# A change to a kernel

A Trainium2 kernel in raw Bass. Each change is traced through the code before it is run; then its result is given, and at the end why.

## The inputs

From the reference program:

~~~python
D_MODEL = 1024
BATCH = 1
SEQ = 512
DEPTH = 2
DEC_BATCH = 8
DEC_SEQ = 1
PAST_LEN = 2048
PAGE_SIZE = 128
PLE_DIM = 256
N_MIXERS = 2
N_A = (DEPTH + 1) // 2
N_B = DEPTH // 2
EPS = 1e-6
ML_HEADS = 4
ML_DV = D_MODEL // ML_HEADS
ML_DK = ML_DV // 2
ML_CHUNK = 64
ML_HK = ML_HEADS * ML_DK
ML_IN = 2 * ML_HK + 2 * D_MODEL + 2 * ML_HEADS
FORGET_BIAS = 3.0
SW_HEADS = 16
SW_KV_HEADS = 4
SW_HD = D_MODEL // SW_HEADS
SW_GROUP = SW_HEADS // SW_KV_HEADS
WINDOW = 128
SW_BLOCK = WINDOW
SW_IN = (SW_HEADS + 2 * SW_KV_HEADS) * SW_HD
ROPE_THETA = 10000.0
D_FF = 2816
CONV_W = 3
kernel_name = "hybrid_mlstm_swa_convffn_decode_step"
_drawn_inputs = setup_inputs
def setup_inputs(seed: int = 0) -> dict:
    key = jax.random.key(seed)
    ks = iter(jax.random.split(key, 32))
    def nrm(shape, scale=1.0):
        return jax.random.normal(next(ks), shape, jnp.float32) * scale
    nbuf = min(WINDOW, PAST_LEN)
    D = D_MODEL
    return {
        "x_prompt": nrm((BATCH, SEQ, D)),
        "x_sample": nrm((DEC_BATCH, DEC_SEQ, D)),
        "p_prompt": nrm((DEPTH, BATCH, SEQ, PLE_DIM)),
        "p_sample": nrm((DEPTH, DEC_BATCH, DEC_SEQ, PLE_DIM)),
        "state_mlstm_C": nrm((N_A, DEC_BATCH, ML_HEADS, ML_DK, ML_DV)),
        "state_mlstm_n": nrm((N_A, DEC_BATCH, ML_HEADS, ML_DK)),
        "state_mlstm_m": nrm((N_A, DEC_BATCH, ML_HEADS)),
        "cache_swa_k": nrm((N_B, DEC_BATCH, nbuf, SW_KV_HEADS, SW_HD)),
        "cache_swa_v": nrm((N_B, DEC_BATCH, nbuf, SW_KV_HEADS, SW_HD)),
        "state_conv": nrm((DEPTH, DEC_BATCH, CONV_W - 1, 2 * D_FF)),
        "g_pre_mix": 1.0 + nrm((DEPTH, D), 0.02),
        "g_post_mix": 1.0 + nrm((DEPTH, D), 0.02),
        "g_pre_ffn": 1.0 + nrm((DEPTH, D), 0.02),
        "g_post_ffn": 1.0 + nrm((DEPTH, D), 0.02),
        "g_ple": 1.0 + nrm((DEPTH, D), 0.02),
        "ml_w_in": nrm((N_A, D, ML_IN), D ** -0.5),
        "ml_b_gate": nrm((N_A, 2 * ML_HEADS), 0.1) + jnp.repeat(jnp.array([0.0, FORGET_BIAS], jnp.float32), ML_HEADS),
        "ml_w_out": nrm((N_A, D, D), D ** -0.5),
        "sw_w_in": nrm((N_B, D, SW_IN), D ** -0.5),
        "sw_sinks": nrm((N_B, SW_HEADS), 0.5),
        "sw_w_out": nrm((N_B, SW_HEADS * SW_HD, D), (SW_HEADS * SW_HD) ** -0.5),
        "ffn_w_up": nrm((DEPTH, D, 2 * D_FF), D ** -0.5),
        "ffn_conv_w": nrm((DEPTH, CONV_W, 2 * D_FF), CONV_W ** -0.5),
        "ffn_conv_b": nrm((DEPTH, 2 * D_FF), 0.02),
        "ffn_w_down": nrm((DEPTH, D_FF, D), D_FF ** -0.5),
        "ple_w_proj": nrm((DEPTH, PLE_DIM, D), PLE_DIM ** -0.5),
        "ple_w_gate": nrm((DEPTH, D, D), D ** -0.5),
    }
def setup_inputs(seed=0):
    import zlib
    import numpy as np
    out = dict(_drawn_inputs(seed))
    spreads = {}
    factors = {'g_post_ffn': 3.377, 'g_ple': 200.0, 'sw_sinks': 8.0}
    for name, (base, spread) in spreads.items():
        noise = np.random.default_rng([zlib.crc32(name.encode()), seed]).standard_normal(out[name].shape)
        drawn = base * np.exp(spread * noise) if base else spread * noise
        out[name] = __import__('jax').numpy.asarray(drawn.astype(out[name].dtype))
    for name, factor in factors.items():
        out[name] = (out[name] * factor).astype(out[name].dtype)
    return out
~~~

## The kernel

This version passes the check below. Parts that the changes do not touch are left out, as marked.

~~~python
from contextlib import ExitStack
import concourse.bass as bass
from concourse import mybir
F32 = mybir.dt.float32
F32R = mybir.dt.float32r
BF16 = mybir.dt.bfloat16
ALU = mybir.AluOpType
ACT = mybir.ActivationFunctionType
AXX = mybir.AxisListType.X
P = 128
D = 1024
KT = D // P
SEQ, DEC = 512, 8
T = SEQ + DEC
HT = T // 2
NL = 2
EPS = 1e-6
NH, DV = 4, 256
DK_SCALE = float(P) ** -0.5
NB = SEQ // P
HD = 64
NKV, NG = 4, 4
NQ = NKV * NG
QK_SCALE = float(HD) ** -0.5
PAST, WINDOW, THETA = 2048, 128, 10000.0
# ... lines 26 to 31 left out
NEG = -1.0e30
# ... lines 33 to 39 stand in the diff
          ("qkv", 12, KT), ("sout", KT, KT),
          ("up1", UP, KT), ("down1", 2 * KT, DKH), ("pw1", 2, KT), ("ple1", KT, KT)]
# ... lines 42 to 44 left out
CHUNK0, SLOT, USED, BEFORE = {}, {}, {}, {}
NRING, NEXTRA = 3, 5
# ... lines 47 to 52 stand in the diff
    CHUNK0[_s] = _c
# ... lines 54 to 64 left out
        SLOT[_c], BEFORE[_c] = _slot, _last.get(_slot)
# ... lines 66 to 68 left out
READ0, YREAD0, ACC0, SUM, MA0 = {}, {}, {}, {}, {}
_r = _y = _a = _n = _m = 0
for _s in ORDER:
    READ0[_s], YREAD0[_s], ACC0[_s], MA0[_s] = _r, _y, _a, _m
# ... lines 73 to 81 left out
        _a += 1 + KT
# ... lines 83 to 90 stand in the diff
        ("sout", 0): 7, ("sout", 1): 8, ("down1", 0): 9, ("down1", 1): 10}
PREROOT = {(s, q): 2 * i + q + 1 for i, s in enumerate(("up0", "ple0", "up1", "ple1")) for q in range(2)}
POST = {"up0": "mout", "ple0": "down0", "up1": "sout", "ple1": "down1"}
G_PRE_MIX, G_POST_MIX, G_PRE_FFN, G_POST_FFN, G_PLE = range(5)
# ... lines 95 to 99 left out
SSTEP = 40
# ... lines 101 to 104 left out
        self.eng, self.sem, self.n = eng, sem, 0
# ... lines 106 to 108 left out
    def link(self, ins):
        self.did(ins)
        self.eng.wait_ge(self.sem, self.n)
def build(nc, g):
    with ExitStack() as ctx:
        def at(name, shape, offset, dt=F32):
            return nc.alloc_sbuf_tensor_at(name, shape, dt, offset=offset)
        def size(shape, width=4):
            n = width
            for s in shape[1:]:
                n *= s
            return (n + 31) // 32 * 32
        class Region:
            def __init__(self, start):
                self.top = start
            def __call__(self, name, shape, dt=F32):
                t = at(name, shape, self.top, dt)
                self.top += size(shape, 2 if dt == BF16 else 4)
                assert self.top <= nc.sbuf_usable_end, (name, self.top - nc.sbuf_usable_end)
                return t
        def sem(name):
            return ctx.enter_context(nc.semaphore(name))
        def psum(name, shape):
            return ctx.enter_context(nc.psum_tensor(name, shape, F32))
        sb = Region((nc.sbuf_base + 31) // 32 * 32)
        h = sb("h", [P, KT, T])
        xH_at = sb.top
        xH = sb("xH", [P, KT, T], F32R)
        xL_at = sb.top
        xL = sb("xL", [P, KT, T], F32R)
        blocks = [KMAX] * NRING + [KT] * NEXTRA
        wH, wL, raw = [], [], []
# ... lines 141 to 153 left out
        rstd = sb("rstd", [P, T])
# ... lines 155 to 163 stand in the diff
        taps = sb("taps", [P, 2, 4])
        sst = sb("sst", [P, 8])
# ... lines 166 to 204 left out
        prob_end = ml.top + size([P, 2, 1280])
# ... lines 206 to 213 stand in the diff
        qmask = ml("qmask", [P, 2, NH, DEC])
# ... lines 215 to 227 left out
        mout = ml("mout", [NH, 1 + DEC])
# ... lines 229 to 239 left out
        sw = Region(low_at)
        vs = sw("vs", [P, 2, T])
# ... lines 242 to 251 stand in the diff
        assert sw.top <= after_px
        sw = Region(after_px)
# ... lines 254 to 260 left out
        kc = sw("kc", [P, DEC, 2, WINDOW + 1])
# ... lines 262 to 272 left out
        sm = sw("sm", [P, 2, 2, 4])
        assert sw.top <= vc_at
        sp = u[:, 0, 2:3 + WINDOW]
# ... lines 276 to 279 left out
        sums = psum("sums", [P, 2, 512])
        side = psum("side", [P, 2, 512])
        s_const, s_x, s_gain, s_gb = sem("const_in"), sem("x_in"), sem("gain_in"), sem("gate_bias_in")
        s_raw = [sem(f"weights_in{k}") for k in range(NRING + NEXTRA)]
# ... lines 284 to 290 stand in the diff
        s_psum, s_psumr = sem("pre_squares_by_group"), sem("pre_squares_by_group_read")
        s_raw0, s_high0, s_low0 = sem("first_weights_in"), sem("first_weights_high"), sem("first_weights_low")
        s_mm, s_read = sem("chunk_done"), sem("tile_read")
        s_eps, s_h = sem("eps_set"), sem("embedding_added")
        s_xh, s_xr, s_sq, s_squ = sem("x_high"), sem("x_ready"), sem("squared"), sem("squares_summed")
# ... lines 296 to 327 left out
                                               sem("sample_scores"), sem("sample_shift"), sem("sample_exp"))
# ... lines 329 to 337 stand in the diff
            return slice(q * HT, (q + 1) * HT)
# ... lines 339 to 346 left out
        def bank(stage, c):
            if stage[:2] == "up":
                return side if c == 2 else tile[c % 2 if c < SPLIT else (c + 1) % 2]
            if stage[:4] == "down":
                return tile[(c + 1) % 2]
            if stage[:3] == "ple":
                return side if c == 2 else tile[(c + 1) % 2 if c < SPLIT else c % 2]
            if stage == "kv":
                return (tile[0], tile[1], side, sums)[c] if c < SPLIT + 1 else tile[c % 2]
            if stage == "qkv" and c == 0:
                return side
            return tile[c % 2]
# ... lines 359 to 368 left out
        def soft_of(gi):
            return (soft_early if gi < BESIDE else soft_late)[:, gi % 2]
        def softT_of(gi):
            return (softT_early if gi < BESIDE else softT_late)[:, gi % 2]
        def sample_block(b, G):
            at0 = NQ + (2 * b + G) * SSTEP - NQ * (b % 2) - NQ // 2 * G
# ... lines 375 to 388 stand in the diff
            sp.dma_start(raw[0][:, KT // 2 * P:KT * P], g.weights["kv"][0, :, KT // 2 * P:KT * P]).then_inc(s_raw[0], 16)
            sp.dma_start(h[:, 3:5, :], g.x[:, 3:5, :]).then_inc(s_x_mid, 16)
            sp.dma_start(h[:, 5:KT, :], g.x[:, 5:KT, :]).then_inc(s_x_rest, 16)
            sp.dma_start(raw[1][:, 0:KT * P], g.weights["kv"][1]).then_inc(s_raw[1], 16)
            def load(stage, k):
                c = CHUNK0[stage] + k
                if BEFORE[c] is not None:
                    sp.wait_ge(s_mm, BEFORE[c] + 1)
# ... lines 397 to 484 left out
        def diagonal(eng, n):
            eng.tensor_tensor(cg[:, 0:SEQ].rearrange("p (b t) -> p b t", b=NB), causal.unsqueeze(1).to_broadcast([P, NB, P]),
                              mspread[n].rearrange("p (b t) -> p b t", b=NB), ALU.subtract).then_inc(s_diag, 1)
        def gated_low(eng, k):
            eng.tensor_tensor(xL[:, k, :], o_tile(k), xH[:, k, :].bitcast(F32), ALU.subtract).then_inc(s_xr, 1)
        @block.gpsimd
# ... lines 491 to 500 stand in the diff
# ... lines 501 to 587 left out
        def _(act):
            chain = Chain(act, s_act)
            def high(stage, k):
                c = CHUNK0[stage] + k
                j, n = SLOT[c], depth(c) * P
                act.wait_ge(s_raw[j], 16 * USED[c])
                nc.scalar.activation(wH[j][:, 0:n], raw[j][:, 0:n], ACT.Copy).then_inc(s_high, 1)
# ... lines 595 to 630 left out
            def first_high(half):
# ... lines 632 to 638 stand in the diff
# ... lines 639 to 657 left out
            nc.scalar.activation(gpart[:], side[:, 0, 0:HT], ACT.Copy).then_inc(s_gpart, 1)
            high("kv", 3)
            act.wait_ge(s_squ, KT)
            nc.scalar.activation(halves(rstd[:]), sums[:, :, 0:HT], ACT.Sqrt, bias=eps[:, 0:1],
# ... lines 662 to 672 stand in the diff
            nc.scalar.activation(srow[:], srow[:], ACT.Exp).then_inc(s_rexp, 1)
# ... lines 674 to 685 left out
            def turn_read(i):
                act.wait_ge(s_turn, i + 1)
                nc.scalar.activation(turned_to(i)[0], side[:, 1, :].rearrange("p (b c) -> p b c", b=NB),
                                     ACT.Copy).then_inc(s_tra, 1)
# ... lines 690 to 698 left out
            def x_high(n):
                act.wait_ge(s_afin, n + 2)
                for k in (2 * n, 2 * n + 1):
                    nc.scalar.activation(xH[:, k, :], o_tile(k), ACT.Copy).then_inc(s_xh, 1)
# ... lines 703 to 893 left out
            def exps(gi):
# ... lines 895 to 926 stand in the diff
                if c == 4:
                    act.wait_ge(s_satt, 1)
                    nc.scalar.activation(xH[:, :, SEQ:T], att[:, :, SEQ:T], ACT.Copy).then_inc(s_xh, 1)
            for c in range(COUNT["qkv"]):
                g = c - FIRST
                if g > 0:
                    turn_read(g - 1)
# ... lines 934 to 940 stand in the diff
                if c == 0:
# ... lines 942 to 954 stand in the diff
                    rotate_part(LASTQ, 0)
                    rotate_part(LASTQ, 1)
# ... lines 957 to 975 stand in the diff
        def _(pe):
            def product(c, w, x, k, out, first, last):
                wh, wl = (t[SLOT[c]][:, w * P:w * P + P] for t in (wH, wL))
# ... lines 979 to 990 left out
            def weights_ready(c):
                pe.wait_ge(s_low, c + 1)
# ... lines 993 to 1037 left out
            X = (xH, xL)
            def gate_parts(k):
                for q in range(2):
                    j = 2 * (k % 2) + q
# ... lines 1042 to 1065 stand in the diff
                for k in range(k0, k1):
                    if c == 0:
                        pe.wait_ge(s_xr, k + 1)
                    mm = product(c, k, X, k, bank("kv", c), k == 0, k == KT - 1)
                if k1 == KT:
                    mm.then_inc(s_mm, 1)
            pe.wait_ge(s_wg, 1)
            pe.wait_ge(s_x, 16)
# ... lines 1074 to 1087 stand in the diff
                for k in range(KT):
# ... lines 1089 to 1098 left out
            mm.then_inc(s_squ, KT)
# ... lines 1100 to 1112 stand in the diff
            def turn_tile(i):
# ... lines 1114 to 1246 left out
            def mixer_units(stage, q, between):
                for k0 in range(KT):
# ... lines 1249 to 1253 left out
                    if q == 0:
# ... lines 1255 to 1267 stand in the diff
                    mm.then_inc(s_mm if q else s_ma, 1)
# ... lines 1269 to 1398 left out
            def turn_values():
# ... lines 1400 to 1406 left out
                for i in range(2):
                    mm = nc.tensor.transpose(sums[0:DEC, 0, i * P:i * P + P], vs[:, i, SEQ:T], ident)
# ... lines 1409 to 1422 stand in the diff
                        m = 2 * n + e
                        k0 = max(HD * m - P, 0)
                        at0 = 1 if e == 0 and n > 0 else 0
                        nc.tensor.matmul(banks[half][:, e, at0 + 2 * HD - HD * m + k0:at0 + 3 * HD], queries[r, gp, m * P:m * P + P],
                                         qk[r, gp // 2, k0:HD * m + HD], start=e == 0, stop=False,
                                         skip_group_check=True)
                for half in range(2):
                    added = bandB[:, 2 * gp + half, :, :, :]
                    if n == 0:
                        nc.tensor.matmul(banks[half][:, 0, HD:2 * HD], spreadB[:], maskedB[:],
                                         start=False, stop=False, skip_group_check=True)
                        mm = nc.tensor.matmul(banks[half][:, :, 2 * HD:3 * HD + 1], spreadB[:],
                                              added[:, 1, 1, :].unsqueeze(1).to_broadcast([P, 2, HD + 1]),
                                              start=False, stop=True, skip_group_check=True)
                    else:
                        mm = nc.tensor.matmul(banks[half].rearrange("p c (b s) -> p c b s", b=2)[:, :, :, 0:HD + 1],
# ... lines 1439 to 1454 stand in the diff
                        mm = nc.tensor.transpose(side[:, half, P:2 * P], earlier[:, P:2 * P], ident)
                    else:
                        nc.tensor.transpose(side[:, half, 0:P], earlier[:, 1:1 + P], ident)
                        nc.tensor.matmul(side[:, half, P:2 * P], later[:, 0:P], ident, is_transpose=True,
# ... lines 1459 to 1475 stand in the diff
                                     start=True, stop=n == 0, skip_group_check=True)
# ... lines 1477 to 1488 left out
                mm.then_inc(s_pv, 1)
            def sample_scores(c0, c1):
                pe.wait_ge(s_qp, 1)
                pe.wait_ge(s_soft, 4 * NB - 1)
# ... lines 1493 to 1499 stand in the diff
            def sample_turn():
                pe.wait_ge(s_spn, 2)
                nc.tensor.transpose(side[:, 0, 0:P], sp[:, 0:P], ident)
                nc.tensor.matmul(side[:, 0, P:2 * P], ones, spd, start=True, stop=True).then_inc(s_spt, 1)
# ... lines 1504 to 1535 left out
            for c in range(2, COUNT["qkv"]):
                g = c - FIRST
                def attend(k):
                    if g > 0 and k == 0:
                        turn(g - 1)
                    if g >= 0 and k == 1:
# ... lines 1542 to 1547 stand in the diff
                    pe.wait_ge(s_soft, g)
                chunk("qkv", c, (pxH, pxL), between=attend)
# ... lines 1550 to 1556 stand in the diff
                if gi + 2 < groups:
# ... lines 1558 to 1575 left out
        def _(dve):
            chain = Chain(dve, s_dve)
            def low(stage, k):
                c = CHUNK0[stage] + k
                j, n = SLOT[c], depth(c) * P
                dve.wait_ge(s_high, c + 1)
                nc.vector.tensor_tensor(wL[j][:, 0:n], raw[j][:, 0:n], wH[j][:, 0:n].bitcast(F32),
                                        ALU.subtract).then_inc(s_low, 1)
# ... lines 1584 to 1632 left out
            def first_low(half):
                dve.wait_ge(s_high if half else s_high0, 1)
                part = slice(half * KT // 2 * P, (half + 1) * KT // 2 * P)
# ... lines 1636 to 1641 stand in the diff
                                    ).then_inc(s_wg, 1)
            for k in range(KT):
# ... lines 1644 to 1647 left out
                dve.wait_ge(s_xh, k + 1)
# ... lines 1649 to 1683 left out
            def shift_rows():
# ... lines 1685 to 1691 left out
                nc.vector.tensor_scalar(srow[:, 2, :], mout[:, 1:], -1.0, None, ALU.mult).then_inc(s_rows, 1)
# ... lines 1693 to 1701 stand in the diff
# ... lines 1702 to 1717 left out
            def turn_read(i):
                dve.wait_ge(s_turn, i + 1)
                if i % 2 == 0:
                    nc.vector.tensor_copy(turned_to(i)[0], side[:, 0, :].rearrange("p (b c) -> p b c", b=NB)
                                          ).then_inc(s_trd, 1)
                if i % 4 == 3:
                    dst = (ktoks, vtoks, vtoks)[i // 4][:].rearrange("b n d -> b (n d)")
                    c = (i // 8) * 512
                    nc.vector.tensor_copy(dst[:, c:c + 512], sums[0:DEC, 0, :]).then_inc(s_tsr, 1)
# ... lines 1727 to 2082 left out
            def sample_queries():
# ... lines 2084 to 2088 left out
                for G in range(2):
                    for half in range(2):
                        r = slice(HD * half, HD * half + HD)
                        last = nc.vector.tensor_copy(
                            by_sample[r, :, G, half * 4:half * 4 + 4].rearrange("p b (g i) -> p b g i", i=2),
                            sample_pairs[r, 2 * G:2 * G + 2, :].rearrange("p g (i b) -> p b g i", i=2))
                last.then_inc(s_qp, 1)
            nsink = sst[:, 7:8]
# ... lines 2097 to 2103 stand in the diff
                dve.wait_ge(s_se, 2)
                chain.link(nc.vector.tensor_tensor(sst[:, 5:6], sst[:, 3:4], sst[:, 4:5], ALU.add))
                chain.link(nc.vector.reciprocal(sst[:, 6:7], sst[:, 5:6]))
                nc.vector.tensor_scalar(sp, sp, sst[:, 6:7], None, ALU.mult).then_inc(s_spn, 1)
                dve.wait_ge(s_spn, 1)
                nc.vector.tensor_scalar(spd, ident, sp[:, WINDOW:WINDOW + 1], None, ALU.mult).then_inc(s_spn, 1)
# ... lines 2110 to 2124 left out
            def sample_attention():
                dve.wait_ge(s_spv, 1)
                chain.link(nc.vector.tensor_tensor(cv[:, 0:P], cv[:, 0:P], side[:, 1, P:2 * P], ALU.add))
                for half in range(2):
                    r = slice(HD * half, HD * half + HD)
                    for G in range(2):
                        last = nc.vector.tensor_copy(att[r, 4 * G:4 * G + 4, SEQ:T],
                                                     c4[r, :, G, 4 * half:4 * half + 4].rearrange("p b j -> p j b"))
                last.then_inc(s_satt, 1)
            def shift(gi):
                k = gi % 2
# ... lines 2136 to 2144 stand in the diff
                lo = first_key(gi)
                dve.wait_ge(s_soft, gi + 1)
                chain.link(nc.vector.reciprocal(sm[:, k, 1, :], sm[:, k, 1, :]))
# ... lines 2148 to 2165 stand in the diff
                    sample_normalise()
# ... lines 2167 to 2169 left out
                    sample_rows_read()
# ... lines 2171 to 2177 stand in the diff
                if c == 0:
# ... lines 2179 to 2181 left out
                if 0 < c < COUNT["qkv"] - 1:
                    low(*ahead("qkv", c + 2))
                if c == 2:
                    turned_values()
# ... lines 2186 to 2219 stand in the diff
    k = w.shape[0] // P
# ... lines 2221 to 2239 left out
    half = HD // 2
# ... lines 2241 to 2245 left out
def kernel(**inputs):
# ... lines 2247 to 2253 left out
    both = lambda x, y: _features(np, np.concatenate([x, y], axis=0))
    hk = NH * P
    gates = 2 * hk + 2 * D + np.arange(2 * NH)
    kv = seq(hk, NH) + seq(2 * hk, KT)
# ... lines 2258 to 2260 left out
    qkv = seq((NQ + NKV) * HD, 2) + seq(NQ * HD, 2) + list(qcols.reshape(KT, P))
    w_in, w_sw = a["ml_w_in"][0], a["sw_w_in"][0]
    data = {
        "w_kv": _weight_chunks(np, w_in, kv), "w_qo": _weight_chunks(np, w_in, qo),
        "w_mout": _weight_chunks(np, a["ml_w_out"][0], seq(0, KT)),
        "w_qkv": _weight_chunks(np, w_sw, qkv),
        "w_sout": _weight_chunks(np, a["sw_w_out"][0][qcols], seq(0, KT)),
    }
    updown = [c for i in range(FT) for c in (P * i + run, FT * P + P * i + run)]
    for layer in range(NL):
# ... lines 2271 to 2276 left out
        data[f"w_pw{layer}"] = np.ascontiguousarray(
# ... lines 2278 to 2290 stand in the diff
    data["c_in"] = np.ascontiguousarray(a["state_mlstm_C"][0].transpose(0, 2, 1, 3))
# ... lines 2292 to 2302 left out
    groups = [order[4 * gp + 2 * i + half] for gp in range(NQ // 4) for half in range(2) for i in range(2)]
# ... lines 2304 to 2309 left out
    outs = {"y": (P, KT, T), "c_p": (P, NH, DV + 1), "m_all": (NH, 1 + DEC), "k_p": (P, 2, WINDOW),
            "v_p": (P, 2, WINDOW), "newrows": (NL, P, UP, 2 + DEC), "conv_old": (NL, P, UP, DEC),
            "c_s": (DEC, P, NH, DV), "n_s": (P, NH, DEC), "k_s": (P, DEC, 2, WINDOW),
            "v_s": (WINDOW, DEC, NKV * HD)}
# ... lines 2314 to 2335 left out
    return tuple(np.ascontiguousarray(x) for x in outputs)
~~~

## The check

Each version is built for the chip and then run in the instruction-level simulator with its race detector on. The run must end, and the outputs must be finite and agree with the reference within bounds. A version can fail by a data race, a semaphore race, a deadlock, NaN or inf, wrong values, a read of memory that it has not written, or a refusal by the build. The simulator fills memory that was never written with NaN and refuses most reads of bytes that still belong to an earlier tile.

## Change 1, to the kernel above

~~~diff
--- before.py
+++ after.py
@@ -33,7 +33,6 @@
 GATE2 = 32
 GROWS = GATE2 + NH
 GIN = KT * 2 * NH
-NGAIN = NL * 5 * KT
 SPLIT = 3
 STAGES = [("kv", 12, KT), ("qo", 12, KT), ("mout", KT, KT),
           ("up0", UP, KT), ("down0", 2 * KT, DKH), ("pw0", 2, KT), ("ple0", KT, KT),
@@ -47,6 +46,7 @@
 FIRST, BESIDE = 7, 5
 LASTQ = COUNT["qkv"] - 1
 MADE = 17
+BOTH = 6
 MOUT_EXTRA = (1, 2, 0, 3, 4)
 _ring, _c, _last, _uses = 0, 0, {}, {}
 for _s in ORDER:
@@ -83,8 +83,8 @@
     for _h in (0, 1) if _s in ("mout", "sout", "down0", "down1") else (0,) if _s == "qkv" else ():
         _n += 1
         SUM[_s, _h] = _n
-XSET = {"kv": 0, "mout": KT, "up0": 2 * KT, "ple0": 4 * KT, "qkv": 6 * KT, "sout": 7 * KT, "up1": 8 * KT + 1,
-        "ple1": 10 * KT + 1}
+XSET = {"kv": 0, "mout": KT, "up0": 2 * KT, "ple0": 4 * KT, "qkv": 6 * KT, "sout": 7 * KT, "up1": 7 * KT + 4 * NB + 1,
+        "ple1": 9 * KT + 4 * NB + 1}
 SQ0 = {"kv": 0, "up0": KT, "ple0": 3 * KT, "up1": 5 * KT, "ple1": 7 * KT}
 ADD0 = {"mout": 0, "down0": 2 * KT, "sout": 4 * KT, "down1": 6 * KT}
 ROOT = {("kv", 0): 1, ("mout", 0): 2, ("mout", 1): 3, ("down0", 0): 4, ("down0", 1): 5, ("qkv", 0): 6,
@@ -155,9 +155,7 @@
         convw = sb("convw", [P, UP, 4])
         prev = sb("prev", [P, UP, CW - 1, DEC])
         newrows = sb("newrows", [P, UP, 2 + DEC])
-        front = sb("front", [P, NGAIN + GIN + 2 * GROWS])
-        gains = front[:, 0:NGAIN].rearrange("p (l n k) -> p l n k", l=NL, n=5)
-        gatein = front[:, NGAIN:]
+        gains = sb("gains", [P, NL, 5, KT])
         const = sb("const", [P, C_ALL])
         eps = sb("eps", [P, 1])
         touch = sb("touch", [P, 1])
@@ -206,8 +204,9 @@
         prob = ml("prob", [P, 2, SEQ + 3 * P])
         inter = prob[:, :, SEQ:]
         prob_at = prob_end - size([P, 2, 1280])
-        wg = at("wg", [P, KT, 32], prob_at)
-        gpart = at("gpart", [P, HT], prob_at + size([P, KT, 32]))
+        gatein = at("gatein", [P, GIN + 2 * GROWS], prob_at)
+        wg = at("wg", [P, KT, 32], prob_at + size([P, GIN + 2 * GROWS]))
+        gpart = at("gpart", [P, HT], prob_at + size([P, GIN + 2 * GROWS]) + size([P, KT, 32]))
         state2 = ml("state2", [P, DV + 1])
         ml.top = prob_end
         vmask = ml("vmask", [STACK, 2, NH, DV], F32R)
@@ -242,10 +241,12 @@
         vst = sw("vst", [P, NB, NKV * HD])
         assert sw.top <= arena
         att = at("att", [P, KT, T], xL_at)
-        sw = Region(xH_at)
+        sw = Region(xH_at + KT // 2 * T * 4)
         soft_early = sw("soft_early", [P, 2, 4, 2 * P + 1])
+        assert sw.top <= xL_at
+        sw = Region(xL_at + KT // 2 * T * 4)
         softT_early = sw("softT_early", [P, 2, 2, 3 * P])
-        assert sw.top <= xL_at
+        assert sw.top <= xL_at + KT * T * 4
         sw = Region(arena + size([P, KT, T]))
         soft_late = sw("soft_late", [P, 2, 4, 2 * P + 1])
         softT_late = sw("softT_late", [P, 2, 2, 3 * P])
@@ -284,7 +285,7 @@
         s_high, s_low = sem("weights_high"), sem("weights_low")
         s_x_tile = [sem(f"x_tile_in{k}") for k in range(2)]
         s_x_mid, s_const_rest = sem("x_middle_in"), sem("const_rest_in")
-        s_wg0, s_wg, s_gpart, s_gsum, s_gread = (sem("gate_weights_zero"),
+        s_gatein, s_wg0, s_wg, s_gpart, s_gsum, s_gread = (sem("gate_weights_in"), sem("gate_weights_zero"),
                                                           sem("gate_weights_ready"), sem("gate_parts_read"),
                                                           sem("gate_rows"), sem("gate_rows_read"))
         s_part, s_partr = sem("squares_by_group"), sem("squares_by_group_read")
@@ -329,9 +330,9 @@
         s_spn, s_spt, s_sptr, s_spv, s_satt = (sem("sample_soft"), sem("sample_turned"), sem("sample_turn_read"),
                                               sem("sample_pv"), sem("sample_att"))
         s_spz, s_spw, s_sprow = sem("sample_soft_zero"), sem("sample_pv_rows"), sem("sample_pv_rows_read")
-        s_z, s_soft, s_norm, s_tu, s_tua, s_tud, s_pv, s_or = (
+        s_z, s_soft, s_norm, s_tu, s_tua, s_tud, s_pv = (
             sem("shift_ready"), sem("soft_exp"), sem("soft_ready"), sem("soft_turned"),
-            sem("soft_read_act"), sem("soft_read_dve"), sem("pv_done"), sem("att_read"))
+            sem("soft_read_act"), sem("soft_read_dve"), sem("pv_done"))
         STORED_L0 = 10
         block = ctx.enter_context(nc.Block())
         def tokens(q):
@@ -375,14 +376,24 @@
             return qpad[:, at0:at0 + 32]
         def sample_columns():
             return qpad[:, NQ:].rearrange("p (c m) -> p c m", m=SSTEP)
+        def score_tile(gi):
+            return tile[gi % 2 if gi < BESIDE else (gi + 1) % 2]
+        def weighed(gi):
+            return sums[:, gi % 2, 0:2 * P].rearrange("p (e c t) -> p c e t", e=2, c=2)
+        def att_part(x, gi):
+            gp, n = divmod(gi, 4)
+            return x[:, 2 * gp:2 * gp + 2, n * P:n * P + P].rearrange("p c (e t) -> p c e t", e=2)
+        def both_on_act(gi):
+            return gi >= BOTH
         def turned(gi):
             return P if gi % 4 == 0 else 0
         def unit_bank(c, q):
             n = (KT * q + c) % 4
             return tile[n // 2][:, n % 2, 0:HT]
-        first_weights, front_in = g.weights["kv"][0, :, 0:KT // 2 * P], g.front
+        first_weights = g.weights["kv"][0, :, 0:KT // 2 * P]
         @block.sync
         def _(sp):
+            sp.dma_start(gains[:], g.gains).then_inc(s_gain, 16)
             sp.dma_start(h[:, 0, :], g.x[:, 0, :]).then_inc(s_x, 16)
             sp.dma_start(h[:, 1, :], g.x[:, 1, :]).then_inc(s_x_tile[0], 16)
             sp.dma_start(h[:, 2, :], g.x[:, 2, :]).then_inc(s_x_tile[1], 16)
@@ -491,10 +502,10 @@
         def _(pool):
             nc.gpsimd.memset(wg[:], 0.0).then_inc(s_wg0, 1)
             nc.gpsimd.memset(eps[:], EPS).then_inc(s_eps, 1)
+            pool.dma_start(gatein[:], g.gate_in).then_inc(s_gatein, 16)
             nc.gpsimd.memset(kst[:].bitcast(F32), 0.0).then_inc(s_zero, 1)
             nc.gpsimd.memset(vst3[:].bitcast(F32), 0.0).then_inc(s_zero, 1)
             nc.gpsimd.memset(vtok[:, :, :, DV:DV + 1], 1.0).then_inc(s_zero, 1)
-            pool.wait_ge(s_raw[1], 16)
             pool.dma_start(gbias[0:GATE2 + NH, :], g.gate_bias).then_inc(s_gb, 16)
             pool.dma_start(minit[:], g.m_in).then_inc(s_st, 16)
             pool.dma_start(nst[:], g.n_in).then_inc(s_st, 16)
@@ -632,7 +643,6 @@
                 act.wait_ge(s_raw[0] if half else s_raw0, 16)
                 part = slice(half * KT // 2 * P, (half + 1) * KT // 2 * P)
                 nc.scalar.activation(wH[0][:, part], raw[0][:, part], ACT.Copy).then_inc(s_high if half else s_high0, 1)
-            act.dma_start(front[:], front_in).then_inc(s_gain, 16)
             act.dma_start(raw[0][:, 0:KT // 2 * P], first_weights).then_inc(s_raw0, 16)
             load_sqrt()
             act.wait_ge(s_gain, 16)
@@ -662,11 +672,10 @@
                                  scale=1.0 / (32 * D)).then_inc(s_root, 1)
             for c in range(COUNT["kv"]):
                 if c == 0:
-                    high("kv", 4)
                     act.wait_ge(s_nabs, 1)
                     chain.link(nc.scalar.activation(u[0:NH, 1, 0:T], u[0:NH, 1, 0:T], ACT.Exp))
                     nc.scalar.activation(u[0:NH, 1, 0:T], u[0:NH, 1, 0:T], ACT.Ln, bias=1.0).then_inc(s_ln, 1)
-                if c >= 3:
+                if c >= 2:
                     high(*ahead("kv", c + 2))
             act.wait_ge(s_rows, 1)
             nc.scalar.activation(erow, brow[:], ACT.Exp, scale=-1.0).then_inc(s_rexp, 1)
@@ -895,32 +904,30 @@
                 w = slice(first_key(gi), 3 * HD + 1)
                 act.wait_ge(s_z, gi + 1)
                 if gi >= 2:
-                    act.wait_ge(s_tu, gi - 1)
+                    act.wait_ge(s_tu, 2 * (gi - 1))
                 k = gi % 2
                 for c in range(4):
                     last = nc.scalar.activation(
-                        soft_of(gi)[:, c, w.start + HD * (c % 2):w.stop + HD * (c % 2)], tile[k][:, c // 2, :].rearrange("p (c s) -> p c s", c=2)[:, c % 2, w],
+                        soft_of(gi)[:, c, w.start + HD * (c % 2):w.stop + HD * (c % 2)], score_tile(gi)[:, c // 2, :].rearrange("p (c s) -> p c s", c=2)[:, c % 2, w],
                         ACT.Exp, bias=sm[:, k, 0, c:c + 1], accum_out=sm[:, k, 1, c:c + 1])
                 last.then_inc(s_soft, 1)
             def turn_read(gi):
-                act.wait_ge(s_tu, gi + 1)
+                act.wait_ge(s_tu, 2 * gi + (2 if both_on_act(gi) else 1))
                 if gi >= 2:
                     act.wait_ge(s_pv, gi - 1)
                 n = slice(turned(gi), 3 * P)
-                nc.scalar.activation(softT_of(gi)[:, 0, n], side[:, 0, n], ACT.Copy).then_inc(s_tua, 1)
-            def att_read(gi):
-                gp, n = divmod(gi, 4)
+                if both_on_act(gi):
+                    step = nc.scalar.activation(softT_of(gi)[:, :, n], side[:, :, n], ACT.Copy)
+                else:
+                    step = nc.scalar.activation(softT_of(gi)[:, 0, n], side[:, 0, n], ACT.Copy)
+                step.then_inc(s_tua, 1)
+            def att_high(gi):
                 act.wait_ge(s_pv, gi + 1)
-                nc.scalar.activation(att[:, 2 * gp:2 * gp + 2, n * P:n * P + P].rearrange("p c (e t) -> p c e t", e=2),
-                                     sums[:, :, 0:P].rearrange("p e (c t) -> p c e t", c=2),
-                                     ACT.Copy).then_inc(s_or, 1)
+                nc.scalar.activation(att_part(xH, gi), weighed(gi), ACT.Copy).then_inc(s_xh, 1)
             groups = 4 * NB
-            def x_high(k):
-                act.wait_ge(s_or, 4 * (k // 2) + 4)
-                nc.scalar.activation(xH[:, k, 0:SEQ], att[:, k, 0:SEQ], ACT.Copy).then_inc(s_xh, 1)
             def sample_exps():
                 act.wait_ge(s_sz, 1)
-                nc.scalar.activation(sp, tile[0][:, 1, 0:WINDOW + 1], ACT.Exp, bias=sst[:, 1:2],
+                nc.scalar.activation(sp, tile[1][:, 1, 0:WINDOW + 1], ACT.Exp, bias=sst[:, 1:2],
                                      accum_out=sst[:, 3:4]).then_inc(s_se, 1)
                 nc.scalar.activation(sst[:, 4:5], sst[:, 2:3], ACT.Exp).then_inc(s_se, 1)
             def x_high_samples(c):
@@ -934,7 +941,7 @@
                 if g >= 0:
                     exps(g)
                 if g > 0:
-                    att_read(g - 1)
+                    att_high(g - 1)
                 high(*ahead("qkv", c + 2))
                 if 2 <= c < LASTQ:
                     rotate(c)
@@ -942,13 +949,13 @@
                     act.wait_ge(s_ss, SUM["qkv", 0])
                     nc.scalar.activation(halves(rstd[:]), sums[:, :, 0:HT], ACT.Sqrt, bias=eps[:, 0:1],
                                          scale=1.0 / D).then_inc(s_root, 1)
+            exps(BESIDE)
             turn_read(BESIDE - 1)
-            exps(BESIDE)
             for gi in range(BESIDE, groups):
                 if gi + 1 < groups:
                     exps(gi + 1)
                 turn_read(gi)
-                att_read(gi - 1)
+                att_high(gi - 1)
                 if gi == 5:
                     act.wait_ge(s_read, READ0["qkv"] + LASTQ + 1)
                     act.wait_ge(s_rotr, LASTQ - 3)
@@ -957,19 +964,9 @@
                 if gi == 6:
                     rotate_part(LASTQ, 2)
                     rotate_part(LASTQ, 3).then_inc(s_rot, 1)
-                if gi == 7:
-                    x_high(0)
                 if gi == 8:
                     high("sout", 2)
-                if gi == 9:
-                    x_high(1)
-                if gi in (10, 11):
-                    x_high(gi - 8)
-                if gi in (13, 14):
-                    x_high(gi - 9)
-            att_read(groups - 1)
-            x_high(6)
-            x_high(7)
+            att_high(groups - 1)
             sample_exps()
             feed_forward(1, "sout", y_sw, x_high_samples)
         @block.tensor
@@ -1042,24 +1039,20 @@
                     mm = nc.tensor.matmul(side[32 * j:32 * j + 32, 0, 0:HT], wg[:, k, :], h[:, k, tokens(q)],
                                           start=(k < 2), stop=(k >= KT - 2), skip_group_check=True)
                 return mm
-            def first_pair(c):
-                wh, wl = ([t[SLOT[c]][:, k * P:k * P + P] for k in range(2)] for t in (wH, wL))
-                out = bank("kv", c)
+            def first_pair():
+                wh, wl = ([t[SLOT[0]][:, k * P:k * P + P] for k in range(2)] for t in (wH, wL))
+                out = bank("kv", 0)
+                pe.wait_ge(s_high0, 1)
                 for k in range(2):
-                    if c == 0:
-                        pe.wait_ge(s_xh, k + 1)
+                    pe.wait_ge(s_xh, k + 1)
                     for q in range(2):
                         nc.tensor.matmul(out[:, q, 0:HT], wh[k], xH[:, k, tokens(q)], start=k == 0, stop=False)
                 for k in range(2):
-                    if c == 0:
-                        pe.wait_ge(s_xr, k + 1)
+                    pe.wait_ge(s_xr, k + 1)
                     for q in range(2):
                         nc.tensor.matmul(out[:, q, 0:HT], wh[k], xL[:, k, tokens(q)], start=False, stop=False)
                     if k == 0:
-                        if c == 0:
-                            pe.wait_ge(s_low0, 1)
-                        else:
-                            weights_ready(c)
+                        pe.wait_ge(s_low0, 1)
                     for q in range(2):
                         nc.tensor.matmul(out[:, q, 0:HT], wl[k], xH[:, k, tokens(q)], start=False, stop=False)
             def first_chunk(c, k0, k1):
@@ -1074,14 +1067,12 @@
             gate_parts(0)
             pe.wait_ge(s_x_tile[0], 16)
             gate_parts(1)
-            pe.wait_ge(s_high0, 1)
-            first_pair(0)
+            first_pair()
             first_chunk(0, 2, KT // 2)
             weights_ready(0)
             first_chunk(0, KT // 2, KT)
-            pe.wait_ge(s_high, 2)
-            first_pair(1)
-            first_chunk(1, 2, KT // 2)
+            weights_ready(1)
+            first_chunk(1, 0, KT // 2)
             pe.wait_ge(s_const, 16)
             pe.wait_ge(s_sq, KT)
             for q in range(2):
@@ -1100,13 +1091,13 @@
             first_chunk(1, 6, KT)
             weights_ready(2)
             pe.wait_ge(s_gpart, 1)
-            first_chunk(2, 0, 1)
+            first_chunk(2, 0, KT // 2)
             pe.wait_ge(s_root, 1)
             for q in range(2):
                 mm = nc.tensor.matmul(sums[0:GROWS, q, 0:HT], gatein[:, GIN + q * GROWS:GIN + (q + 1) * GROWS], gpart[:],
                                       start=True, stop=True)
             mm.then_inc(s_gsum, 1)
-            first_chunk(2, 1, KT)
+            first_chunk(2, KT // 2, KT)
             for c in range(SPLIT, COUNT["kv"]):
                 free_after("kv", c)
                 chunk("kv", c, X)
@@ -1255,13 +1246,15 @@
                         weights_ready(c)
                     if n >= 4:
                         pe.wait_ge(s_yr, YREAD0[stage] + n - 3)
-                    if n == 1 and stage == "sout":
+                    if n == 3 and stage == "sout":
                         pe.wait_ge(s_se, 1)
                     for k in range(KT):
-                        if n == 0:
+                        if n == 0 and stage == "mout":
                             pe.wait_ge(s_xr, XSET[stage] + k + 1)
+                        if n == 0 and stage == "sout":
+                            pe.wait_ge(s_xr, XSET[stage] + 4 * (k // 2) + 4)
                         if n == KT and k == 0 and stage == "sout":
-                            pe.wait_ge(s_xr, XSET[stage] + KT + 1)
+                            pe.wait_ge(s_xr, XSET[stage] + 4 * NB + 1)
                         mm = half_product(c, k, X, k, q, unit_bank(k0, q), k == 0, k == KT - 1)
                         if q == 1:
                             between(k0, k)
@@ -1409,14 +1402,16 @@
                 mm.then_inc(s_vt, 1)
             def window_scores(gi):
                 gp, n = divmod(gi, 4)
-                if gi <= BESIDE:
+                if gi < BESIDE:
                     pe.wait_ge(s_read, READ0["qkv"] + FIRST + gi)
                 if gi == 0:
                     pe.wait_ge(s_made, MADE)
                 pe.wait_ge(s_rope, 4 + 2 * gp)
-                if gi >= 2:
-                    pe.wait_ge(s_soft, gi - 1)
-                banks = [tile[gi % 2][:, half, :].rearrange("p (c s) -> p c s", c=2) for half in range(2)]
+                if gi == BESIDE + 1:
+                    pe.wait_ge(s_read, READ0["qkv"] + LASTQ + 1)
+                elif gi >= 2:
+                    pe.wait_ge(s_soft, gi if gi == BESIDE else gi - 1)
+                banks = [score_tile(gi)[:, half, :].rearrange("p (c s) -> p c s", c=2) for half in range(2)]
                 for e in range(2):
                     for half in range(2):
                         r = slice(HD * half, HD * half + HD)
@@ -1439,16 +1434,16 @@
                                               spreadB[:], added, start=False, stop=True, skip_group_check=True)
                 mm.then_inc(s_score, 1)
             def turn(gi):
-                pe.wait_ge(s_norm, gi + 1)
                 if gi >= 1:
                     pe.wait_ge(s_tua, gi)
-                    pe.wait_ge(s_tud, gi)
+                    pe.wait_ge(s_tud, min(gi, BOTH))
                 if gi == 0:
                     pe.wait_ge(s_swk, 1)
                 if gi == BESIDE:
                     pe.wait_ge(s_swk, 2)
                 soft = soft_of(gi)
                 for half in range(2):
+                    pe.wait_ge(s_norm, 2 * gi + half + 1)
                     earlier, later = soft[:, 2 * half, :], soft[:, 2 * half + 1, :]
                     nc.tensor.transpose(side[:, half, 2 * P:3 * P], later[:, P:2 * P], ident)
                     if gi % 4 == 0:
@@ -1459,17 +1454,17 @@
                                          start=True, stop=False, skip_group_check=True)
                         mm = nc.tensor.matmul(side[:, half, P:2 * P], earlier[:, 1 + P:1 + 2 * P], ident, is_transpose=True,
                                               start=False, stop=True, skip_group_check=True)
-                mm.then_inc(s_tu, 1)
+                    mm.then_inc(s_tu, 1)
             def weigh(gi):
                 gp, n = divmod(gi, 4)
                 pe.wait_ge(s_tua, gi + 1)
-                pe.wait_ge(s_tud, gi + 1)
-                if gi >= 1:
-                    pe.wait_ge(s_or, gi)
+                pe.wait_ge(s_tud, min(gi + 1, BOTH))
+                if gi >= 2:
+                    pe.wait_ge(s_xr, XSET["sout"] + gi - 1)
                 if gi == 0:
                     pe.wait_ge(s_vtr, 3)
                 heads = [slice((2 * (gp // 2) + half) * HD, (2 * (gp // 2) + half + 1) * HD) for half in range(2)]
-                outs = [[sums[HD * half:HD * half + HD, e, 0:P] for e in range(2)] for half in range(2)]
+                outs = [[sums[HD * half:HD * half + HD, gi % 2, e * P:e * P + P] for e in range(2)] for half in range(2)]
                 lower, upper = slice(0, HD), slice(HD, P)
                 for half in range(2):
                     nc.tensor.matmul(outs[half][1], vst[:, n, heads[half]], softT_of(gi)[:, half, 2 * P:3 * P],
@@ -1493,7 +1488,7 @@
                 for c in range(c0, c1):
                     t, j = divmod(c, 4)
                     b, G = 2 * j + t // 2, t % 2
-                    mm = nc.tensor.matmul(tile[0][32 * j:32 * j + 32, 1, 0:WINDOW + 1], sample_block(b, G), kc[:, b, G, :],
+                    mm = nc.tensor.matmul(tile[1][32 * j:32 * j + 32, 1, 0:WINDOW + 1], sample_block(b, G), kc[:, b, G, :],
                                           start=t == 0, stop=t == 3, skip_group_check=True)
                 if c1 == 2 * DEC:
                     mm.then_inc(s_sps, 1)
@@ -1542,6 +1537,8 @@
                         window_scores(g)
                     if g > 0 and k == 4:
                         weigh(g - 1)
+                    if c == LASTQ and k == KT - 2:
+                        window_scores(BESIDE)
                 if c > 2:
                     free_after("qkv", c)
                 if g > 0:
@@ -1550,7 +1547,6 @@
                 if c == 2:
                     turn_values()
             turn(BESIDE - 1)
-            window_scores(BESIDE)
             window_scores(BESIDE + 1)
             weigh(BESIDE - 1)
             for gi in range(BESIDE, groups):
@@ -1636,6 +1632,7 @@
                 nc.vector.tensor_tensor(wL[0][:, part], raw[0][:, part], wH[0][:, part].bitcast(F32), ALU.subtract
                                         ).then_inc(s_low if half else s_low0, 1)
             dve.wait_ge(s_gain, 16)
+            dve.wait_ge(s_gatein, 16)
             dve.wait_ge(s_wg0, 1)
             nc.vector.tensor_tensor(wg[:, :, 0:2 * NH], gatein[:, 0:GIN].rearrange("p (k m) -> p k m", k=KT),
                                     gains[:, 0, G_PRE_MIX, :].unsqueeze(2).to_broadcast([P, KT, 2 * NH]), ALU.mult
@@ -1693,9 +1690,8 @@
             for c in range(COUNT["kv"]):
                 if c == 0:
                     kv_gates()
-                    low("kv", 4)
                 scaled_read("kv", c, kvq[:, c, :])
-                if c > 2:
+                if c > 1:
                     low(*ahead("kv", c + 2))
                 if c == 1:
                     running_gates()
@@ -2097,7 +2093,7 @@
             c4 = cv[:, 0:P].rearrange("p (b g e) -> p b g e", b=DEC, g=2)
             def sample_shift():
                 dve.wait_ge(s_sps, 1)
-                chain.link(nc.vector.tensor_reduce(sst[:, 0:1], tile[0][:, 1, 0:WINDOW + 1], AXX, ALU.max, negate=True))
+                chain.link(nc.vector.tensor_reduce(sst[:, 0:1], tile[1][:, 1, 0:WINDOW + 1], AXX, ALU.max, negate=True))
                 chain.link(nc.vector.tensor_tensor(sst[:, 1:2], sst[:, 0:1], nsink, ALU.min))
                 nc.vector.tensor_tensor(sst[:, 2:3], sst[:, 1:2], nsink, ALU.subtract).then_inc(s_sz, 1)
             def sample_normalise():
@@ -2136,9 +2132,9 @@
                 lo = first_key(gi)
                 dve.wait_ge(s_score, NH + gi + 1)
                 if gi >= 2:
-                    dve.wait_ge(s_norm, gi - 1)
+                    dve.wait_ge(s_norm, 2 * (gi - 1))
                 nc.vector.tensor_reduce(
-                    sm[:, k, 0, :], tile[k][:].rearrange("p i (c s) -> p (i c) s", c=2)[:, :, lo:3 * HD + 1],
+                    sm[:, k, 0, :], score_tile(gi)[:].rearrange("p i (c s) -> p (i c) s", c=2)[:, :, lo:3 * HD + 1],
                     AXX, ALU.max, negate=True).then_inc(s_z, 1)
             def normalise(gi):
                 k = gi % 2
@@ -2148,18 +2144,19 @@
                 for c in range(4):
                     at0 = HD if c % 2 else 1 if gi % 4 else 0
                     keys = soft_of(gi)[:, c, at0 + lo:at0 + 3 * HD]
-                    last = nc.vector.tensor_scalar(keys, keys, sm[:, k, 1, c:c + 1], None, ALU.mult)
-                last.then_inc(s_norm, 1)
+                    step = nc.vector.tensor_scalar(keys, keys, sm[:, k, 1, c:c + 1], None, ALU.mult)
+                    if c % 2:
+                        step.then_inc(s_norm, 1)
             def turn_read(gi):
-                dve.wait_ge(s_tu, gi + 1)
+                dve.wait_ge(s_tu, 2 * gi + 2)
                 if gi >= 2:
                     dve.wait_ge(s_pv, gi - 1)
                 n = slice(turned(gi), 3 * P)
                 nc.vector.tensor_copy(softT_of(gi)[:, 1, n], side[:, 1, n]).then_inc(s_tud, 1)
             groups = 4 * NB
-            def x_low_att(k):
-                dve.wait_ge(s_xh, XSET["sout"] + k + 1)
-                nc.vector.tensor_tensor(xL[:, k, 0:SEQ], att[:, k, 0:SEQ], xH[:, k, 0:SEQ].bitcast(F32), ALU.subtract
+            def att_low(gi):
+                dve.wait_ge(s_xh, XSET["sout"] + gi + 1)
+                nc.vector.tensor_tensor(att_part(xL, gi), weighed(gi), att_part(xH, gi).bitcast(F32), ALU.subtract
                                         ).then_inc(s_xr, 1)
             def sample_steps(c):
                 if c == 0:
@@ -2171,7 +2168,7 @@
                 if c == 4:
                     sample_attention()
                 if c == 5:
-                    dve.wait_ge(s_xh, XSET["sout"] + KT + 1)
+                    dve.wait_ge(s_xh, XSET["sout"] + 4 * NB + 1)
                     nc.vector.tensor_tensor(xL[:, :, SEQ:T], att[:, :, SEQ:T], xH[:, :, SEQ:T].bitcast(F32), ALU.subtract
                                             ).then_inc(s_xr, 1)
             for c in range(COUNT["qkv"]):
@@ -2186,34 +2183,36 @@
                 g = c + 1 - FIRST
                 if 0 < g <= BESIDE:
                     turn_read(g - 1)
-                if g >= 0:
+                if 0 <= g < BESIDE:
                     shift(g)
+                if 1 < g <= BESIDE:
+                    att_low(g - 2)
                 if 2 <= c < LASTQ:
                     rope(c)
                 if 0 <= g < BESIDE:
                     normalise(g)
                 if c == LASTQ - 1:
                     low("sout", 1)
+                    shift(BESIDE)
             for gi in range(BESIDE, groups):
                 if gi + 1 < groups:
                     shift(gi + 1)
                 normalise(gi)
+                if BESIDE < gi <= BOTH:
+                    turn_read(gi - 1)
                 if gi > BESIDE:
-                    turn_read(gi - 1)
+                    att_low(gi - 2)
                 if gi == 7:
                     rope_products(LASTQ)
                 if gi == 8:
                     rope_sum(LASTQ)
                 if gi == 9:
                     sample_queries()
-                if 10 <= gi <= 14:
-                    x_low_att(gi - 10)
                 if gi == groups - 1:
                     clear_acc()
-                    turn_read(gi)
                     sample_shift()
-            for k in range(5, KT):
-                x_low_att(k)
+            att_low(groups - 2)
+            att_low(groups - 1)
             low("sout", 2)
             feed_forward(1, "sout", y_sw, sample_steps)
 def _weight_chunks(np, w, groups):
@@ -2278,13 +2277,15 @@
             pw.reshape(2, 4, P, EKT * P).transpose(0, 2, 1, 3).reshape(2, P, 4 * EKT * P))
     data["x"] = both(a["x_prompt"][0], a["x_sample"][:, 0])
     data["p"] = np.stack([both(a["p_prompt"][i, 0], a["p_sample"][i, :, 0]) for i in range(NL)])
-    gains = np.stack([a[n] for n in ("g_pre_mix", "g_post_mix", "g_pre_ffn", "g_post_ffn", "g_ple")], axis=1)
+    data["gains"] = np.ascontiguousarray(np.stack(
+        [a[n] for n in ("g_pre_mix", "g_post_mix", "g_pre_ffn", "g_post_ffn", "g_ple")], axis=1
+    ).reshape(NL, 5, KT, P).transpose(3, 0, 1, 2))
     pick = np.zeros((P, 2, GROWS), np.float32)
     for j in range(4):
         for r in range(2 * NH):
             pick[32 * j + r, j % 2, r if r < NH else GATE2 + r - NH] = 1.0
-    data["front"] = np.ascontiguousarray(np.concatenate(
-        [gains.reshape(NL * 5 * KT, P).T, w_in[:, gates].reshape(KT, P, 2 * NH).transpose(1, 0, 2).reshape(P, GIN), pick.reshape(P, 2 * GROWS)], axis=1))
+    data["gate_in"] = np.ascontiguousarray(np.concatenate(
+        [w_in[:, gates].reshape(KT, P, 2 * NH).transpose(1, 0, 2).reshape(P, GIN), pick.reshape(P, 2 * GROWS)], axis=1))
     gb = np.zeros((GATE2 + NH, 1), np.float32)
     gb[0:NH, 0], gb[GATE2:, 0] = a["ml_b_gate"][0, :NH], a["ml_b_gate"][0, NH:]
     data["gate_bias"] = gb
~~~

### Trace

Step 1. The hunks, in order.
- NGAIN goes and BOTH = 6 arrives. XSET for up1 becomes 7·8+16+1 = 73, and for ple1 72+17 = 89.
- SBUF: `front` splits into `gains` and a `gatein` placed at prob_at, with wg and gpart behind it. soft_early moves to the upper half of xH and softT_early to the upper half of xL.
- Semaphores: s_gatein added, s_or removed.
- Helpers score_tile, weighed, att_part and both_on_act are added.
- DMAs: gains on SP, gatein on Pool; Pool's s_raw[1] wait goes.
- Kv weights: high/low of chunk 4 move to c == 2, and first_pair serves chunk 0 only.
- Attention: s_tu and s_norm count per half. ACT reads both transposed halves from group 6 on. att_high/att_low write xH/xL straight from `sums`, whose bank is gi%2. window_scores(5) moves into chunk 11.
- Sample scores move to tile[1] bank 1. The sout waits and the host data change.

Step 2. Front data. gatein is 64+72 = 136 floats, 544 bytes; wg is 1024 and gpart 1040. The sum of 2608 lies inside the 10240 reserved at prob_at, below state2 at 7168. DVE waits s_gain, s_gatein and s_wg0 before building wg. PE reads gatein's pick columns only after s_wg, so the DMA is covered transitively. Their last read is the matmul that also last reads gpart, so both die together. Host gains, (NL,5,KT,P) transposed to (P,NL,5,KT), match the tile. Six names meet six semaphores, and seven meet seven.

Step 3. Kv weights. ACT runs high 3 before its loop, then c = 2 gives high 4; DVE gives low 4 at c = 2 after reading chunk 2. PE needs low 4 only for chunk 4. Chunk 1 now waits s_low ≥ 2, which also covers s_high. Its x tiles were all awaited in chunk 0. The gate sum still follows s_root, hence the rstd read of sums. No cycle appears.

Step 4. Space. soft_early is 2·4·257·4 = 8224 bytes against 8320 in half of xH; softT_early is 6144 in half of xL. Do att writes hit them while live? att_part touches tiles 2gp, 2gp+1; tiles 4..7 begin at gi = 8. att_high(8) waits s_pv ≥ 9, after turn(4) and weigh(4). att_low(8) follows through s_xh. Groups 0..7 stay in tiles 0..3.

Step 5. Score tiles. Groups 3, 4, 5, 6, 7 use tile 1, 0, 0, 1, 0. window_scores(5) waits s_soft ≥ 5, so exps(4) is done with tile[0]. Group 6 waits for the read of chunk 11, tile[1]'s last user. Group 7 waits s_soft ≥ 6, so exps(5) is done. Chunk 10's read is already awaited by window_scores(4). shift, exps and scores all use score_tile.

Step 6. exps(5) may now run before chunk 11 ends. Does soft_late overwrite a px tile still being read? It starts at arena + 16640; the px layout is left out, but suppose a px tile starts there. soft_late[1] covers bytes 4112..8223 of it, tiles 1 (tail) to 3 at 2080 bytes each. window_scores(5) is placed at k = 6, and matmuls complete in program order, as the Trainium skill's TensorE page states. Products k = 0..6 are therefore finished when s_score reaches NH+6, and the remaining one reads tile 7. soft_late[0], for group 6, waits s_tu ≥ 10, after chunk 11. Under that layout the overlap is harmless.

Step 7. Counts. normalise increments at c = 1 and 3, so turn's waits 2gi+1 and 2gi+2 match the halves. exps(gi) waits 2(gi-1), the completion of turn(gi-2). shift(gi) waits the same count of s_norm. DVE turn reads are 0..4 in the chunk loop and 5 at gi = 6, six in all, matching min(gi,6). ACT takes 6..15, waiting 2gi+2. In the early groups ACT reads side bank 0 while PE writes bank 1, which are separate banks.

Step 8. Progress. DVE c = 10: turn_read(3), shift(4), att_low(2), normalise(4), low sout 1, shift(5). PE in chunk 11 gives turn(3), scores(4), weigh(3) (needs s_xr 58, given at DVE c = 9), then scores(5) after exps(4). ACT c = 11 supplies turn_read(3), exps(4), att_high(3) and high sout 1. DVE c = 11 does att_low(3). At PE gi = 6, weigh(5) needs s_tud 6: DVE gi = 6 first needs scores(7) and s_soft 7. window_scores(gi+2) belongs to the partly hidden loop; exps(6) needs turn(4) and, through shift(6), scores(6). weigh(6) needs att_low(4), done in that same DVE trip. At the end weigh(15) needs att_low(13), which precedes sample_shift. No deadlock is seen.

Step 9. Totals. att_high runs 0..3, then 4..14, then 15: 16. att_low runs 0..3, 4..13, 14, 15: 16. The samples make 17, so 56+17 = 73 matches XSET. sout's k waits 4(k//2)+4, exactly the groups filling tile k. weigh(gi) waits gi-1 lows, releasing bank gi%2 from both ACT and DVE readers. ACT and DVE reads of one bank are ordered by s_xh.

Step 10. Layout. outs column e·128 + c·64 + t agrees with weighed's `(e c t)`, and att_part places e·64 + t in tile 2gp+c. The subtraction takes one PSUM input and one SBUF input, legal for VectorE.

Step 11. Both e outputs now share one bank and the same quadrants. `outs[half][1]` opens with start=True and stop=n==0, so for n > 0 it is added to later. The PSUM page says a second first_mm there clears its bits. If outs[half][0] starts between the two, the first sum is lost; row tiles at partitions 0..63 and 64..127 writing that one bank could also collide. The remaining matmuls are left out. If the outs[1] pair completes before outs[0] opens, the values are right. Nothing printed shows the bad order.

Step 12. Samples. Scores go to tile[1] bank 1 after s_soft ≥ 15: group 14 used tile[1], group 15 uses tile[0]. sample_shift and sample_exps read the same place. unit_bank n = 3 is tile[1][:,1], and the s_se wait moved to n == 3. tile[0]'s group 15 is released because weigh(15) needs s_tua 16.

Step 13. All printed counts and overlays close. The riskiest access is the shared `sums` bank in weigh, whose reuse is closed by `pe.wait_ge(s_xr, XSET["sout"] + gi - 1)`, while its start order rests on unseen lines. The forecast is a pass, with wrong values as the chief alternative.

Verdict before the run: it passes the check (chance of passing: 71 in 100).

### Result

The version failed with a data race.

~~~text
PsumBankConflict: PSUM bank conflict (core 0): PE WRITE(sums) and the earlier PE WRITE(sums) both use PSUM bank 5, partitions 0-31, and nothing orders them: the earlier instruction is PE instruction #6011 and engine PE is only synchronized with PE instructions through #5976. PSUM collision: two Tensor Engine matmuls from different row tiles (stationary operands at SBUF partitions 0 and 64, tiling mode 64x64) write the same PSUM bank quadrant (partitions 0-63 and 0-63) without ordering. The PE array runs different row tiles of one tiling mode concurrently; on trn2 this is NRT error 1004 (PSUM_COLLISION) at 4 or more fp32 columns per matmul and silently wrong sums at 1-2 columns.
Prior Instruction I-8974 :  PE Matmult out=[dt.float32@sums_set+512:[[1024, 64], [1, 128]]] in=[dt.float32@softT_early_145_set+896:[[1536, 64], [1, 128]], dt.float32@vst_142_set+256:[[1024, 64], [1, 64]]] start_tensor_calc=False stop_tensor_calc=True tile_size=(64, 64) tile_position=(0, 0) 
Current Instruction I-8976 :  PE Matmult out=[dt.float32@sums_set+640:[[1024, 64], [1, 128]]] in=[dt.float32@softT_early_145_set+99200:[[1536, 64], [1, 128]], dt.float32@vst_142_set+65536:[[1024, 64], [1, 64]]] start_tensor_calc=False stop_tensor_calc=True tile_size=(64, 64) tile_position=(64, 0) 
~~~

## Trying a fix

Step 11 named this collision. sums_set+512 and +640 are `outs[0][0]` and `outs[0][1]` of one odd group, both in bank `gi % 2`; row tiles 0 and 64 write partitions 0-63. Restoring one bank per `e` separates them, but then each group must await `att_low(gi - 1)`.

~~~diff
--- before.py
+++ after.py
@@ -380,5 +380,5 @@
             return tile[gi % 2 if gi < BESIDE else (gi + 1) % 2]
         def weighed(gi):
-            return sums[:, gi % 2, 0:2 * P].rearrange("p (e c t) -> p c e t", e=2, c=2)
+            return sums[:, :, 0:P].rearrange("p e (c t) -> p c e t", c=2)
         def att_part(x, gi):
             gp, n = divmod(gi, 4)
@@ -1460,10 +1460,10 @@
                 pe.wait_ge(s_tua, gi + 1)
                 pe.wait_ge(s_tud, min(gi + 1, BOTH))
-                if gi >= 2:
-                    pe.wait_ge(s_xr, XSET["sout"] + gi - 1)
+                if gi >= 1:
+                    pe.wait_ge(s_xr, XSET["sout"] + gi)
                 if gi == 0:
                     pe.wait_ge(s_vtr, 3)
                 heads = [slice((2 * (gp // 2) + half) * HD, (2 * (gp // 2) + half + 1) * HD) for half in range(2)]
-                outs = [[sums[HD * half:HD * half + HD, gi % 2, e * P:e * P + P] for e in range(2)] for half in range(2)]
+                outs = [[sums[HD * half:HD * half + HD, e, 0:P] for e in range(2)] for half in range(2)]
                 lower, upper = slice(0, HD), slice(HD, P)
                 for half in range(2):
@@ -2210,7 +2210,7 @@
                     sample_queries()
                 if gi == groups - 1:
+                    att_low(groups - 2)
                     clear_acc()
                     sample_shift()
-            att_low(groups - 2)
             att_low(groups - 1)
             low("sout", 2)
~~~

The two row tiles and the two accumulation groups regain separate banks, and every group awaits both readers of the last. The stricter wait risks a deadlock: `att_low(gi - 1)` needs only scores, turns and exps that likely precede `weigh(gi)`. Moving `att_low(groups - 2)` ahead of `sample_shift` removes the doubtful end. The `soft_late` overlay on left-out px tiles may still hide a second fault; a pass is likelier. Chance of passing: 77 in 100.

The patched version passed the check.

The run confirms that the two row tiles no longer meet in one bank and that the new order ends; the patched version was not run on a chip. The patch cures the fault and gives up the overlap of `weigh(gi)` with the reads of group gi - 1. The forecast's "needs only scores, turns and exps" is false: `att_low` also waits on `s_xh`, from `att_high`. Moving `att_low(groups - 2)`, a guard against left-out lines, was not tested alone, so the run does not show that it was needed.

## Why change 1 failed

The rule is stated by the message and by the Trainium skill's PSUM page: different row tiles of one tiling mode may not write one bank and quadrant at the same time, and program order on TensorE does not prevent it. Before the change, `sums[..., e, 0:P]` kept the two `e` outputs in separate banks.

A chip would be harmed too: the outputs are 128 fp32 columns wide, and both sources give error 1004 from four columns up.

The trace in hindsight. Step 11 went wrong. It wrote that "row tiles at partitions 0..63 and 64..127 writing that one bank could also collide", then closed with "Nothing printed shows the bad order". A row-tile collision needs no bad order: concurrent tiles with nothing ordering them are enough. The printed `lower, upper = slice(0, HD), slice(HD, P)` beside `outs` pointed to contractions over 64-row halves.

The step's other question also deserved more weight. `outs[half][1]` opens first with `start=True`. The message shows I-8974 closing e = 0 with start False, so that group's opening, likely with start=True, fell between e = 1's opening and I-8976. On the PSUM page's rule it would clear e = 1's bits, and I-8976 would overwrite the first sum. This is likely, and no run shows it. The patched version has separate banks, so it does not have this fault.

Step 6 judges `soft_late[1]` on a supposed px layout, so the printed lines do not close that overlay, and step 13's "All printed counts and overlays close" said too much. Step 13 also left the row tiles out: for the shared bank it named only the start order as open. Step 9's count of the reads, on which the stricter wait rests, holds.

To carry over. When a change packs PSUM outputs that had separate banks into one, list each matmul's stationary start partition and start flag per bank and quadrant. Different row tiles of one tiling mode can collide there despite program order if nothing else orders them, and a second start clears the first group's bits, which loses its sum if that group still has a matmul to come.
